# A change to a kernel

A Trainium2 kernel in raw Bass. Each change is traced through the code before it is run; then its result is given, and at the end why.

## The inputs

From the reference program:

~~~python
D_MODEL = 2048
BATCH = 1
SEQ = 256
DEPTH = 2
S5_WIDTH = D_MODEL // 2
S5_GROUP = 16
S5_GROUPS = S5_WIDTH // S5_GROUP
S5_STATE = 64
DA_HEADS = 8
DA_HEAD_DIM = 64
DA_V_DIM = 2 * DA_HEAD_DIM
DA_WIDTH = DA_HEADS * DA_V_DIM
E_IN = 2 * S5_WIDTH + 4 * DA_WIDTH
E_OUT = S5_WIDTH + DA_WIDTH
FOX_HEADS = 16
FOX_HEAD_DIM = D_MODEL // FOX_HEADS
FOX_WIDTH = FOX_HEADS * FOX_HEAD_DIM
O_IN = 4 * FOX_WIDTH + FOX_HEADS
Q_BLOCK = 128
N_EVEN = (DEPTH + 1) // 2
N_ODD = DEPTH // 2
EPS = 1e-6
kernel_name = "hybrid_s5_diffattn_fox_block"
~~~

The reference program's inputs, by name, type and shape:

~~~text
x: float32 [1, 256, 2048]
e_norm: float32 [1, 2048]
e_w_in: float32 [1, 2048, 6144]
e_w_out: float32 [1, 2048, 2048]
s5_lambda_re: float32 [1, 64, 64]
s5_lambda_im: float32 [1, 64, 64]
s5_log_dt: float32 [1, 64]
s5_b_re: float32 [1, 64, 64, 16]
s5_b_im: float32 [1, 64, 64, 16]
s5_c_re: float32 [1, 64, 16, 64]
s5_c_im: float32 [1, 64, 16, 64]
s5_d: float32 [1, 1024]
s5_w_glu: float32 [1, 1024, 1024]
s5_b_glu: float32 [1, 1024]
da_q_norm: float32 [1, 128]
da_k_norm: float32 [1, 128]
da_lambda_q1: float32 [1, 64]
da_lambda_k1: float32 [1, 64]
da_lambda_q2: float32 [1, 64]
da_lambda_k2: float32 [1, 64]
da_out_norm: float32 [1, 128]
o_norm: float32 [1, 2048]
o_w_in: float32 [1, 2048, 8208]
o_b_f: float32 [1, 16]
o_w_out: float32 [1, 2048, 2048]
fox_q_norm: float32 [1, 128]
fox_k_norm: float32 [1, 128]
~~~

## The kernel

This version passes the check below. Parts that the changes do not touch are left out, as marked.

~~~python
from contextlib import ExitStack
import math
import numpy as np
import concourse.bass as bass
from concourse import mybir
F32 = mybir.dt.float32
F32R = mybir.dt.float32r
I32 = mybir.dt.int32
ALU = mybir.AluOpType
ACT = mybir.ActivationFunctionType
AX = mybir.AxisListType
P = 128
T = 256
NT = T // P
D = 2048
KT = D // P
CW = 512
UK = 2
UNITS = KT // UK
RING = 4
LEAD, TLEAD = 3, 2
S5W = 1024
CT = S5W // P
GP = 32
HOP = 4
NCH = T // HOP
TB = 8
TH = TB // 2
DA_PAIRS = 4
FOX_GROUPS = 4
FOX_HEADS = 4
FOX_UNITS = 4 * UNITS
HD = 128
EPS = 1e-6
FAR = 1e30
MAGIC = 1.5 * 2.0 ** 23
TWO_PI = 2.0 * math.pi
PI_A = 6.28125
PI_B = float(np.float32(round((TWO_PI - PI_A) * 2.0 ** 17) / 2.0 ** 17))
PI_C = float(np.float32(TWO_PI - PI_A - PI_B))
SIN_SCALE = 6.283185
CH_S5 = 0
CH_DA = CH_S5 + 2
CH_Z = CH_DA + 2 * DA_PAIRS
CH_GLU = CH_Z + 2
CH_OUT0 = CH_GLU + 1
CH_FOX = CH_OUT0 + D // CW
CH_OUT1 = CH_FOX + 4 * FOX_GROUPS
CH_END = CH_OUT1 + D // CW
FREE_DA = 1
FREE_Z = FREE_DA + DA_PAIRS
FREE_FOX = FREE_Z + 1
FREE_OUT1 = FREE_FOX + 2 * FOX_GROUPS
SCR, CON = 13192, 2246
LAMBDA_INIT = 0.8 - 0.6 * math.exp(-0.3 * 0)
FOX_LINKS, FOX_POOL_LINKS = 12, 4
TAB_SLOT, FAR_SLOT, BA_SLOT = [0, 0], [-6, -4], [-8, -2]
T_SLOT = [-1, -1, -1, -1]
# ... lines 59 to 65 stand in the diff
MIX_SLOT = [2, 5]
PT_SLOT = [4, 6]
PV_SLOT = [5, 8]
YT_SLOT = [8, 13]
V_SLOT, SILU_SLOT = 3, 6
SQUARE_SLOT, SUM_SLOT, NORM_SLOT = [8, 10], [8, 9], [11, 11]
FOX_QKT = {20: 0, 22: 1, 24: 2, 26: 3}
FOX_SC = {21: 0, 23: 1, 25: 2, 27: 3}
FOX_EXP = {22: 0, 24: 1, 26: 2, 28: 3}
FOX_PT = {29: 0, 31: 1}
LATE_PV = {1: 0, 3: 1, 5: 2, 6: 3}
LATE_PT = {2: 2, 4: 3}
LATE_YT = {3: 0, 5: 1, 7: 2, 8: 3}
OUT1_PV = {0: 0, 1: 1, 2: 2, 3: 3}
OUT1_PT = {0: 2, 1: 3}
OUT1_YT = {2: 0, 3: 1, 4: 2, 5: 3}
OUT0_KT = (8, 10, 12, 14, 0, 2, 4, 6)
class Count:
    def __init__(self, sem):
        self.sem, self.base, self.local, self.it, self.per = sem, 0, 0, None, 0
    def enter(self, it, per):
        self.it, self.per, self.local = it, per, 0
    def leave(self, trips):
        assert self.local == self.per, (self.local, self.per)
        self.base += self.per * trips
        self.it, self.local = None, 0
    def inc(self, ins):
        ins.then_inc(self.sem, 1)
        if self.it is None:
            self.base += 1
        else:
            self.local += 1
        return ins
    def value(self):
        return self.base if self.it is None else self.it * self.per + (self.base + self.local)
def build(nc, d, out_dram):
    ctx = ExitStack()
    with ctx:
        def sb(name, shape, dt=F32):
            return ctx.enter_context(nc.sbuf_tensor(name, shape, dt))
        def sem(name):
            return ctx.enter_context(nc.semaphore(name))
        raw = sb("raw", [P, RING, UK * CW])
        wh = sb("wh", [P, RING, UK * CW], F32R)
        wl = sb("wl", [P, RING, UK * CW], F32R)
        xh = sb("xh", [P, KT, T], F32R)
        xl = sb("xl", [P, KT, T], F32R)
        with nc.sbuf_tensor("early", [P, 4, CT * T], F32) as early:
            pass
        yh = sb("yh", [P, KT, T], F32R)
        yl = sb("yl", [P, KT, T], F32R)
        res = sb("res", [P, NT, D])
        uz = sb("uz", [P, KT, T])
        scr = sb("scr", [P, SCR])
        con = sb("con", [P, CON])
        used = {"scr": 0, "con": 0}
        def carve(name, *shape, parts=P):
            buf = scr if name == "scr" else con
            n = int(np.prod(shape))
            at = used[name]
            used[name] += n
            assert used[name] <= (SCR if name == "scr" else CON), (name, used[name])
            v = buf[0:parts, at:at + n]
            if len(shape) == 2:
                v = v.rearrange("p (a b) -> p a b", a=shape[0])
            if len(shape) == 3:
                v = v.rearrange("p (a b c) -> p a b c", a=shape[0], b=shape[1])
            return v
        ident = carve("con", P)
        ones = carve("con", P)
        upto = carve("con", P)
        dist = carve("con", 3 * P)
        mask = carve("con", 3 * P)
        steps = carve("con", NCH)
        later = carve("con", NCH)
        rbc = carve("con", T)
        colp = carve("con", 53)
        lamv = carve("con", 4, 64)
        small = carve("con", 256)
        e_col, o_col, d_col, bg_col = colp[:, 0:16], colp[:, 16:32], colp[:, 32:40], colp[:, 40:48]
# ... lines 146 to 222 left out
        ca_t, *cc = [flat[:, at:at + 640].rearrange("p (i k h) -> p i k h", i=TB, k=5) for at in (3072, 3840, 4480)]
# ... lines 224 to 235 left out
        ca = keep[:, 0:2560].rearrange("p (r i k h) -> p r i (k h)", r=2, i=TB, k=5)
# ... lines 237 to 260 left out
        c_ps_in, bc_b, bc_c, pw_done, zeros = (sem(n) for n in
            ("c_ps_in", "bc_b", "bc_c", "pw_done", "zeros"))
        tab_ang, tab_abs, tab_done = (sem(n) for n in ("tab_ang", "tab_abs", "tab_done"))
        u4_done, slopes = sem("u4_done"), sem("slopes")
        ba_done, cc_done, ca_done, dd_done, steps_done, group_done = (sem(n) for n in
            ("ba_done", "cc_done", "ca_done", "dd_done", "steps_done", "group_done"))
        t_ps, xin_sb, near_ps, near_sb, x_ps, x_read, h_done, y_ps = (sem(n) for n in
            ("t_ps", "xin_sb", "near_ps", "near_sb", "x_ps", "x_read", "h_done", "y_ps"))
        gelu_done, s5_hi, s5_lo, v_out = sem("gelu_done"), sem("s5_hi"), sem("s5_lo"), sem("v_out")
        qk_sq, qk_ss, qk_rn, qk_ready = sem("qk_sq"), sem("qk_ss"), sem("qk_rn"), sem("qk_ready")
# ... lines 271 to 301 left out
        def _(sp):
            def load(c, j, src):
                dst = raw[:, j % RING, :]
                if isinstance(c, int) and (c, j) == (0, 0):
                    sp.dma_start(dst[:, 0:CW], src[:, 0, :]).then_inc(raw_half, 16)
                    sp.dma_start(dst[:, CW:2 * CW], src[:, 1, :]).then_inc(raw_in[0], 32)
                elif len(src.shape) == 3:
                    sp.dma_start(dst.rearrange("p (k n) -> p k n", k=src.shape[1]), src).then_inc(raw_in[j % RING], 32)
                else:
                    dst = dst.rearrange("p (k b n) -> p k b n", k=UK, b=2)
                    for k in range(UK):
                        sp.dma_start(dst[:, k, :, :], src[:, k, :, :]).then_inc(raw_in[j % RING], 16)
# ... lines 314 to 321 left out
            def s5_cols(j):
                if c == 0:
                    q = slice(j * UK * P, (j + 1) * UK * P)
# ... lines 325 to 339 left out
            sp.wait_ge(y_ps, DA_PAIRS)
# ... lines 341 to 358 left out
        def _(pe):
# ... lines 360 to 563 left out
            def s5_near(i, h):
                pe.wait_ge(xin_sb, 4 * i + (3 + h))
                if h == 0:
                    pe.wait_ge(cc_done, 2 * i + 2)
                    pe.wait_ge(dd_done, i + 1)
                o = (xb, yb)[h]
                for e in range(TH):
                    t, at = TH * h + e, e * 64
                    for r in range(2):
                        nc.tensor.matmul(o[0:32, at:at + 64], ba[:, r, t, 0:32],
                                         cc[r][:, t, 0:HOP, :].rearrange("p k h -> p (k h)"), start=r == 0, stop=False)
# ... lines 575 to 595 left out
            def s5_out_y(i, h):
                pe.wait_ge(h_done, 2 * i + (h + 1))
                if h == 0:
                    pe.wait_ge(ca_done, i + 1)
                for e in range(TH):
                    t = TH * h + e
                    for r in range(2):
                        mm = nc.tensor.matmul(xb[:, t * NCH + 1:(t + 1) * NCH], ca[:, r, t, 32:32 + P],
                                              hst[h][:, r, e * NCH:(e + 1) * NCH - 1], start=False, stop=r == 1,
                                              skip_group_check=True)
                if h:
                    mm.then_inc(y_ps, 1)
# ... lines 608 to 794 left out
        def split_hi(act, c, j):
# ... lines 796 to 799 left out
            nc.scalar.activation(wh[:, j % RING, :], raw[:, j % RING, :], ACT.Copy).then_inc(hi_done, 1)
# ... lines 801 to 804 left out
            nc.vector.tensor_tensor(wl[:, j % RING, :], raw[:, j % RING, :],
                                    wh[:, j % RING, :].bitcast(F32), ALU.subtract).then_inc(lo_done, 1)
        @block.scalar
        def _(act):
            link = act_link.inc
            def bc(src, n):
                return src.rearrange("(a n) -> a n", a=1).to_broadcast([P, n])
            act.dma_start(rows_e, d["e_norm"][0].rearrange("(a n) -> a n", n=P)).then_inc(rows_in, 16)
            small = [(rows[at:at + n, :], d[name][0].rearrange("(a n) -> a n", n=P), par_in) for at, name, n in
                     ((0, "o_norm", 16), (16, "s5_d", 8), (24, "s5_b_glu", 8), (32, "da_q_norm", 1),
                      (33, "da_k_norm", 1), (34, "fox_q_norm", 1), (35, "fox_k_norm", 1), (36, "da_out_norm", 1))]
            small += [(lamr_r, d["s5_lambda_re"][0].rearrange("(a b) p -> a (b p)", b=2), par_in),
                      (lami_r, d["s5_lambda_im"][0].rearrange("(a b) p -> a (b p)", b=2), par_in),
                      (ldt_in, d["s5_log_dt"][0].rearrange("(a b) -> a b", b=2), par_in),
                      (bf, bc(d["o_b_f"][0], 16), par_in)]
            matrices = [(b_n[:, at, :, :], d[name][0].rearrange("(a b) p h -> (b p) a h", b=2), s5_in)
                      for at, name in ((0, "s5_b_re"), (1, "s5_b_im"))]
            small += [(lamv[:, k, :], bc(d[name][0], 64), bc_in) for k, name in
                      enumerate(("da_lambda_q1", "da_lambda_k1", "da_lambda_q2", "da_lambda_k2"))]
            matrices += [(c_n[:, at, :, g, :], d[name][0].rearrange("(a b) h p -> (b h) a p", b=8), s5_in)
                      for at, name in ((0, "s5_c_re"), (1, "s5_c_im")) for g in range(2)]
            def tiles_up(b):
                act.wait_ge(tile_ps, b + 1)
                for e in range(2):
                    kt = 2 * b + e
                    nc.scalar.activation(xh[:, kt, :], bank[4 + b % 2][:, e * T:(e + 1) * T],
                                         ACT.Copy, scale=e_col[:, kt:kt + 1]).then_inc(tile_hi, 1)
            def squares(t):
                nc.scalar.activation(junk, res[:, t, :], ACT.Square, accum_out=ssq[:, t:t + 1]).then_inc(ssq_done, 1)
                act.wait_ge(ssq_done, t + 1)
            act.wait_ge(prm_ps, 1)
            nc.scalar.activation(e_col, xb[:, 0:16], ACT.Copy).then_inc(prm_ld, 1)
            act.wait_ge(prm_ld, 1)
            tiles_up(0)
            act.wait_ge(raw_half, 16)
            nc.scalar.activation(wh[:, 0, 0:CW], raw[:, 0, 0:CW], ACT.Copy).then_inc(hi_half, 1)
            act.wait_ge(raw_in[0], 32)
            nc.scalar.activation(wh[:, 0, CW:2 * CW], raw[:, 0, CW:2 * CW], ACT.Copy).then_inc(hi_done, 1)
            tiles_up(1)
            for j in range(1, LEAD):
                split_hi(act, 0, j)
            def chunk_tokens(half, k):
                act.wait_ge(acc_free[half], 2)
                s, q = k // 4, k % 4
                src = uz[32 * q:32 * q + 32, 4 * half:4 * half + 4, :].rearrange("p k (c s) -> p k c s", s=HOP)
                dst = u4[32 * s:32 * s + 32, 16 * half:16 * half + 16, :].rearrange("p (k q) c -> p k q c", q=4)
                ins = nc.scalar.activation(dst[:, :, q, :], src[:, :, :, HOP - 1 - s], ACT.Copy)
                if k == 15:
                    ins.then_inc(u4_done, 1)
            def c_out(k):
                act.wait_ge(c_ps_in, k + 1)
                for g in range(2):
                    at = slice(64 * g, 64 * g + 64)
                    src = bank[4 + k][at, :].rearrange("p (b i g h) -> p b i g h", b=2, g=2, h=16)[:, :, :, g, :]
                    dst = bc_all[at, 2 * (k % 2):2 * (k % 2) + 2, 2 + k // 2, :].rearrange("p b (i h) -> p b i h", h=16)
                    ins = nc.scalar.activation(dst, src, ACT.Copy, scale=1.0 if k < 2 else -1.0)
                ins.then_inc(bc_c, 1)
            def table(k):
                half = slice(TB * k, TB * k + TB)
                act.wait_ge(tab_ang, k + 1)
                nc.scalar.activation(cos_t[:, half, :], sin_t[:, half, :], ACT.Abs).then_inc(tab_abs, 1)
                nc.scalar.activation(sin_t[:, half, :], sin_t[:, half, :], ACT.Sin, scale=SIN_SCALE)
                act.wait_ge(tab_abs, k + 1)
                nc.scalar.activation(cos_t[:, half, :], cos_t[:, half, :], ACT.Sin, scale=-SIN_SCALE, bias=half_pi)\
                    .then_inc(tab_done, 1)
            def s5_turned(i, k):
                act.wait_ge(t_ps, 4 * i + (k + 1))
                if k == 0:
                    act.wait_ge(x_ps, 2 * i)
                nc.scalar.activation(xin[:, 2 * k:2 * k + 2, :, :].rearrange("p i r n -> p (i r n)"), (xb, yb)[k % 2][:, :],
                                     ACT.Copy).then_inc(xin_sb, 1)
            def s5_near(i, h):
                act.wait_ge(near_ps, 2 * i + (h + 1))
                if h == 0:
                    act.wait_ge(y_ps, i) if i else act.wait_ge(zeros, 2)
                    act.wait_ge(group_done, 1)
                src = (xb, yb)[h][0:32, 0:256].rearrange("p (i k c) -> p i k c", i=TH, k=HOP)
                for s in range(HOP):
                    dst = near[32 * s:32 * s + 32, TH * h:TH * h + TH, :].rearrange("p i (k g c) -> p i k g c", k=HOP, g=2)
                    for g in range(2):
# ... lines 885 to 900 stand in the diff
                for q in range(4):
                    dst = uz[32 * q:32 * q + 32, 2 * i:2 * i + 2, :].rearrange("p k (c s) -> p k c s", s=HOP)
                    ins = nc.scalar.activation(dst[:, :, :, k], src[:, :, q, :], ACT.Gelu_apprx_tanh)
                ins.then_inc(gelu_done, 1)
            def s5_high(i):
                act.wait_ge(gelu_done, HOP * i + HOP)
                nc.scalar.activation(yh[:, 2 * i:2 * i + 2, :], uz[:, 2 * i:2 * i + 2, :], ACT.Copy).then_inc(s5_hi, 1)
            def s5(n, s):
                for i in range(DA_PAIRS):
                    at = s5_at(n, s, i)
                    if TAB_SLOT[1] + 1 == at:
                        table(i)
                    for k in range(4):
# ... lines 914 to 921 stand in the diff
                        if GELU_SLOT[k] == at:
                            s5_gelu(i, k)
                    if HIGH_SLOT == at:
                        s5_high(i)
            def params(c, j):
                if (c, j) == (1, 3):
                    act.wait_ge(prm_ps, 2)
                    nc.scalar.activation(colp[:, 16:53], xb[:, 160:197], ACT.Copy).then_inc(prm_ld, 1)
                if (c, j) == (1, 5):
                    act.wait_ge(prm_ang, 1)
                    nc.scalar.activation(prm[3], prm[2], ACT.Exp).then_inc(prm_exp, 1)
                if (c, j) == (1, 6):
                    act.wait_ge(prm_ang, 2)
                    nc.scalar.activation(mag_all, prm[4], ACT.Exp, scale=float(HOP))
                    nc.scalar.activation(prm[9], prm[4], ACT.Exp).then_inc(prm_exp, 1)
                    act.wait_ge(lambda_done, 1)
                    nc.scalar.activation(lt[:, 2:4], lt[:, 0:2], ACT.Exp).then_inc(prm_exp, 1)
                    act.wait_ge(prm_ang, 3)
                    nc.scalar.activation(prm[11], prm[10], ACT.Sin, scale=SIN_SCALE).then_inc(prm_trig, 1)
                    nc.scalar.activation(prm[13], prm[10], ACT.Abs).then_inc(prm_trig, 1)
                    act.wait_ge(prm_trig, 2)
                    nc.scalar.activation(prm[12], prm[13], ACT.Sin, scale=-SIN_SCALE, bias=half_pi).then_inc(prm_trig, 1)
            for c in range(2):
                for j in range(UNITS):
                    if c == 0 and j + TLEAD < UNITS:
                        tiles_up(j + TLEAD)
                    split_hi(act, c, j + LEAD)
                    if c == 0:
                        for dst, src, arrived in small[2 * j:2 * j + 2]:
                            act.dma_start(dst, src).then_inc(arrived, 16)
                        if 5 <= j < 5 + NT:
                            squares(j - 5)
                    else:
                        if j < 6:
                            dst, src, arrived = matrices[j]
                            act.dma_start(dst, src).then_inc(arrived, 16)
                        params(c, j)
                        if j >= 3:
                            for k in (2 * j - 6, 2 * j - 5):
                                chunk_tokens(k // 16, k % 16)
            def setup(s):
                for k in (10 + 2 * s, 11 + 2 * s) if s < 6 else (16 + s,):
                    chunk_tokens(k // 16, k % 16)
                if 4 <= s < 8:
                    c_out(s - 4)
            def gate():
                act.wait_ge(acc_free[1], FREE_FOX + 1)
                nc.scalar.activation(uz[:, CT:2 * CT, :], uz[:, CT:2 * CT, :], ACT.Silu).then_inc(silu_done, 1)
            def qk_out(i):
                act.wait_ge(unit_used, i * (2 * UNITS) + (UNITS * (CH_DA + 1) + 1))
                if not (isinstance(i, int) and i == 0):
                    act.wait_ge(qkt_ps, i * 2)
                nc.scalar.activation(qk[:, 0, :], acc[0][0][:, :], ACT.Copy, scale=r_tok[:, 0:1])
                nc.scalar.activation(qk[:, 1, :], acc[0][1][:, :], ACT.Copy, scale=r_tok[:, 1:2]).then_inc(acc_free[0], 1)
            def qk_square(i, t):
                first = isinstance(i, int) and i == 0
                act.wait_ge(acc_free[0], i + (FREE_DA + 2))
                if t or not first:
                    act.wait_ge(qk_ss, i * NT + t)
                if t == 0 and not first:
                    act.wait_ge(p_ready, i * 2)
                nc.scalar.activation(s_sb[:, 1:4:2, 0:T], qk[:, t, :].rearrange("p (a b) -> p a b", a=2), ACT.Square)\
                    .then_inc(qk_sq, 1)
            def v_out_of(i):
                act.wait_ge(unit_used, i * (2 * UNITS) + (UNITS * (CH_DA + 2) + 1))
                if not (isinstance(i, int) and i == 0):
                    act.wait_ge(y_ready, i * 2 + 1)
                for t in range(NT):
                    ins = nc.scalar.activation(vz[:, t, 0:T], acc[1][t][:, 0:T], ACT.Copy, scale=r_tok[:, t:t + 1])
                ins.then_inc(v_out, 1)
            def z_out(i):
                act.wait_ge(v_out, i + 1)
                for t in range(NT):
                    ins = nc.scalar.activation(vz[:, t, T:2 * T], acc[1][t][:, T:2 * T], ACT.Silu, scale=r_tok[:, t:t + 1])
                ins.then_inc(acc_free[1], 1)
            def qkt_out(a, h):
                act.wait_ge(qkt_ps, head_no(a, h) + 1)
                o = (trb, yb)[h]
                for c in range(2):
                    nc.scalar.activation(s_sb[:, 2 * h + c, 0:T], o[:, 0:T], ACT.Copy, scale=g_half[:, c:c + 1])
                nc.scalar.activation(qkt[:, h, 1, :], o[:, T:2 * T], ACT.Copy, scale=g_qk[0][:, 1:2]).then_inc(qkt_sb, 1)
# ... lines 1003 to 1009 left out
            def pt_out(a, h):
                n = head_no(a, h)
                act.wait_ge(pt_ps, n + 1)
                nc.scalar.activation(p_t[:, h, :], trb[:, 0:3 * P], ACT.Copy).then_inc(pt_sb, 1)
# ... lines 1014 to 1019 left out
            def yt_out(a, h):
# ... lines 1021 to 1023 left out
                nc.scalar.activation(yh[:, bass.ds(kt, 1), :], (trb, scb)[h][:, 0:T].rearrange("p (a t) -> p a t", a=1), ACT.Copy,
# ... lines 1025 to 1059 left out
            def fox_out(i, c):
# ... lines 1061 to 1070 left out
                for t in range(NT):
                    ins = nc.scalar.activation(x[:, t, :], acc[c % 2][t][:, :], ACT.Silu if c == 3 else ACT.Copy,
# ... lines 1073 to 1079 left out
            def fox_cols(i, h):
# ... lines 1081 to 1083 left out
                nc.scalar.activation(cq[:, 2 * (h % 2):2 * (h % 2) + 2].rearrange("p (a b) -> p a b", b=1),
                                     c_sb[:, :, bass.ds(place(act, FOX_HEADS * i + h), 1)], ACT.Copy).then_inc(fox_cq, 1)
            def fox_qkt_out(i, h):
# ... lines 1087 to 1090 left out
                for b in range(2):
                    ins = nc.scalar.activation(qkt[:, h % 2, b, :], trb[:, b * T:(b + 1) * T], ACT.Copy,
# ... lines 1093 to 1101 left out
            def fox_pt_out(i, h):
                act.wait_ge(pt_ps, fox_no(i, h) + 1)
                act.wait_ge(pv_ps, fox_no(i, h) - 1)
                nc.scalar.activation(p_t[:, h % 2, :], trb[:, 0:3 * P], ACT.Copy).then_inc(pt_sb, 1)
            def fox_yt_out(i, h):
                act.wait_ge(yt_ps, fox_no(i, h) + 1)
                kt = place(act, FOX_HEADS * i + h)
                nc.scalar.activation(yh[:, bass.ds(kt, 1), :], xb[:, 0:T].rearrange("p (a t) -> p a t", a=1), ACT.Copy)\
# ... lines 1110 to 1144 left out
            def glu_up(n):
                act.wait_ge(glu_y, n + 1)
                nc.scalar.activation(yh[:, n, :], uz[:, n, :], ACT.Copy).then_inc(glu_hi, 1)
# ... lines 1148 to 1155 left out
            def x1_up(n):
                for e in range(4):
# ... lines 1158 to 1160 left out
                    nc.scalar.activation(xh[:, kt, :], bank[4 + 2 * (n % 2) + e // 2][:, e % 2 * T:(e % 2 + 1) * T],
                                         ACT.Copy, scale=o_col[:, kt:kt + 1]).then_inc(x1_hi, 1)
# ... lines 1163 to 1178 left out
            def side(s):
                if s == 0:
                    x1_up(3)
                if s == 2:
                    act.wait_ge(wf_in, 16)
                    nc.scalar.activation(wf2[:, :, 0:16], wf, ACT.Copy).then_inc(wf_hi, 1)
                if s == 8:
                    act.wait_ge(f_ps, 1)
                    nc.scalar.activation(f_sb, yb[0:32, 0:T], ACT.Copy).then_inc(f_sbuf, 1)
# ... lines 1188 to 1195 left out
                if s == 13:
                    act.wait_ge(c_ps, 1)
                    nc.scalar.activation(c_sb, yb[:, 64:96].rearrange("p (a b) -> p a b", a=2), ACT.Copy).then_inc(c_done, 1)
# ... lines 1199 to 1221 left out
        def _(dve):
            def link(ins):
                dve_link.inc(ins)
                dve.wait_ge(dve_link.sem, dve_link.value())
# ... lines 1226 to 1240 left out
            for half, done, then in ((0, hi_half, lo_half), (1, hi_done, lo_done)):
                at = slice(half * CW, (half + 1) * CW)
# ... lines 1243 to 1328 left out
            def gains():
# ... lines 1330 to 1337 left out
                for c in range(2):
                    rows_of = slice(64 * c, 64 * c + 64)
# ... lines 1340 to 1350 left out
            def angles(k, part):
                batch = slice(TB * k, TB * k + TB)
# ... lines 1353 to 1367 left out
            def s5_far(i, r):
                if r == 0 and i:
                    dve.wait_ge(y_ps, i)
                if r == 0 and not i:
                    dve.wait_ge(bc_c, 4)
                    dve.wait_ge(zeros, 2)
                a_ = slice(TB * i, TB * i + TB)
# ... lines 1375 to 1378 left out
                times(cc[r], r, 0)
                link(times(ca_t, 1 - r, 1))
                flat_of = "p i k h -> p (i k h)"
                v.tensor_tensor(cc[r].rearrange(flat_of), cc[r].rearrange(flat_of), ca_t.rearrange(flat_of),
                                ALU.subtract if r else ALU.add).then_inc(cc_done, 1)
                dve.wait_ge(cc_done, 2 * i + (r + 1))
# ... lines 1385 to 1388 left out
            def s5_powers(i, r):
                a_ = slice(TB * i, TB * i + TB)
# ... lines 1391 to 1396 left out
                if r == 0 and not i:
                    dve.wait_ge(zeros, 1)
                times(ba_t[0], 0, r)
                link(times(ba_t[1], 1, 1 - r))
                for g in range(2):
                    at = slice(64 * g, 64 * g + 64)
# ... lines 1403 to 1414 left out
            def tables_of(i, h):
                at = slice(TB * i + TH * h, TB * i + TH * h + TH)
                return [x[:, at, :].rearrange("p (r i) c -> p r (i c)", r=1).to_broadcast([P, 2, TH * NCH])
                        for x in (cos_t, sin_t)]
            def rotate_in(i, h):
                dve.wait_ge(x_ps, 2 * i + (h + 1))
                if h == 0:
                    dve.wait_ge(tab_done, i + 1)
                    dve.wait_ge(y_ps, i)
                else:
                    dve.wait_ge(near_ps, 2 * i + 2)
                    dve.wait_ge(ca_done, i + 1)
# ... lines 1427 to 1435 left out
            def rotate_out(i, h):
                if h == 0:
                    dve.wait_ge(near_ps, 2 * i + 2)
                    dve.wait_ge(ca_done, i + 1)
# ... lines 1440 to 1450 left out
            def s5_low(i):
                dve.wait_ge(s5_hi, i + 1)
                at = slice(2 * i, 2 * i + 2)
# ... lines 1454 to 1478 left out
            def cols_out(c, at):
                dve.wait_ge(unit_used, UNITS * (c + 1) + 1)
                for half in range(2):
                    o = acc[c % 2][half][:, :].rearrange("p (a t) -> p a t", a=2)
                    ins = v.tensor_tensor(uz[:, at + 2 * half:at + 2 * half + 2, :], o,
# ... lines 1484 to 1709 left out
                    dve.wait_ge(c_done, 2)
                    link(v.tensor_copy(nck[0:16, 0, :], nct))
                    v.tensor_copy(nks[0:16, :], nck[0:16, 0, :].bitcast(F32))
                    v.tensor_tensor(nks[32:48, :], nct, nck[0:16, 0, :].bitcast(F32), ALU.subtract).then_inc(c_split, 1)
                if s == 12:
                    dve.wait_ge(f_ln, 1)
                    link(v.tensor_scalar(ls, ls, 0.0, None, ALU.min))
                    v.tensor_tensor(ls, ls, lsa, ALU.subtract).then_inc(f_ls, 1)
            for s in range(FOX_UNITS):
                split_lo(dve, CH_FOX + s // UNITS, s % UNITS + LEAD)
                fox_early(0, s)
                side(s)
            with dve.Fori(1, FOX_GROUPS) as i:
                dve_link.enter(i - 1, FOX_LINKS)
                for s in range(FOX_UNITS):
                    split_lo(dve, 4 * i + (CH_FOX + s // UNITS), s % UNITS + LEAD)
                    fox_late(i - 1, s, LATE_PV, LATE_YT)
                    fox_early(i, s)
            dve_link.leave(FOX_GROUPS - 1)
            for n in range(4):
                for j in range(UNITS):
                    if UNITS * (CH_OUT1 + n) + j + LEAD < UNITS * CH_END:
                        split_lo(dve, CH_OUT1 + n, j + LEAD)
                    if n == 0:
                        fox_late(FOX_GROUPS - 1, j, OUT1_PV, OUT1_YT)
                if n == 3:
                    dve.wait_ge(first_half, 1)
                else:
                    dve.wait_ge(unit_used, UNITS * (CH_OUT1 + n + 1) + 1)
                if n == 0:
                    dve.wait_ge(x1_kept, 4)
                for t in range(NT):
                    if n == 3 and t == 1:
                        dve.wait_ge(unit_used, UNITS * (CH_OUT1 + n + 1) + 1)
                    at = res[:, t, n * CW:(n + 1) * CW]
                    v.tensor_tensor(at, at, acc[n % 2][t][:, :], ALU.add).then_inc(x1_done, 1)
        @block.gpsimd
        def _(pool):
            g = nc.gpsimd
            def link(ins):
                pool_link.inc(ins)
                pool.wait_ge(pool_link.sem, pool_link.value())
            link(g.memset(ident, 0.0))
            link(g.affine_select(out=ident, in_=ident, compare_op=ALU.not_equal, fill=1.0, base=0,
                                 pattern=[[-1, P]], channel_multiplier=1))
            g.memset(ones, 1.0).then_inc(pool_const, 1)
            link(g.iota(pint.bitcast(I32), pattern=[[0, 1]], base=0, channel_multiplier=1))
            link(g.iota(iot[:, 0:NCH].bitcast(I32), pattern=[[HOP, NCH]], base=0, channel_multiplier=0))
            g.tensor_copy(steps, iot[:, 0:NCH].bitcast(I32)).then_inc(steps_done, 1)
            link(g.memset(later, 1.0))
            link(g.memset(later[:, 0:1], 0.0))
            g.memset(ba, 0.0).then_inc(zeros, 1)
            link(g.iota(iot[:, T:2 * T].bitcast(I32), pattern=[[-1, T]], base=P, channel_multiplier=1))
            link(g.iota(iot[:, 2 * T:2 * T + P].bitcast(I32), pattern=[[-1, P]], base=0, channel_multiplier=1))
            link(g.tensor_copy(dist, iot[:, T:2 * T + P].bitcast(I32)))
            link(g.memset(mask, 0.0))
            link(g.memset(upto, 1.0))
            for o, w, base in ((0, T, P), (T, P, 0)):
                for m, fill in ((dist, FAR), (mask, -FAR)):
                    link(g.affine_select(out=m[:, o:o + w], in_=m[:, o:o + w], compare_op=ALU.is_ge, fill=fill,
                                         base=base, pattern=[[-1, w]], channel_multiplier=1))
            g.affine_select(out=upto, in_=upto, compare_op=ALU.is_ge, fill=0.0,
                            base=0, pattern=[[1, P]], channel_multiplier=-1).then_inc(pool_const, 1)
            pool.wait_ge(ssq_done, 2)
            pool.wait_ge(slopes, 1)
            link(g.tensor_scalar(ssq, ssq, 1.0 / D, EPS, ALU.mult, ALU.add))
            g.tensor_tensor(r_tok, ssq, expo[:, 0:2], ALU.pow).then_inc(r_done, 1)
            def qk_norm(i, t):
                n = CW // 64
                pool.wait_ge(qk_ss, i * NT + (t + 1))
                at = slice(t * n, (t + 1) * n)
                g.tensor_tensor(rnn[:, at], ssn[:, at], expo[:, at], ALU.pow).then_inc(qk_rn, 1)
            def fox_norm(i, b, t):
                m = 4 * (2 * b + t)
                pool.wait_ge(qk_ss, 4 * i + (2 * DA_PAIRS + 2 * b + t + 1))
                link(g.tensor_tensor(rnn[:, m:m + 4], ssn[:, m:m + 4], expo[:, m:m + 4], ALU.pow))
                x = (q_f, k_f)[b][:, t, :].rearrange("p (s e) -> p s e", e=HD)
                rn = rnn[:, m:m + 4].rearrange("p (s e) -> p s e", e=1)
                g.tensor_tensor(x, x, rn.to_broadcast([P, 4, HD]), ALU.mult).then_inc(qk_ready, 1)
            def out_norm(a, h):
# ... lines 1790 to 1795 stand in the diff
                if i < DA_PAIRS:
                    qk_norm(i, 0)
                if i:
# ... lines 1799 to 1804 stand in the diff
            for n in range(4):
                pool.wait_ge(x1_done, 2 * (n + 1))
                for t in range(NT):
                    ins = g.tensor_copy(res[:, t, n * CW:(n + 1) * CW], x1_st[n % 2][:, t, :])
                ins.then_inc(x1_kept, 1)
            pool.wait_ge(r2_sum, 1)
            link(g.tensor_scalar(ssr, ssr, 1.0 / D, EPS, ALU.mult, ALU.add))
            g.tensor_tensor(r2_tok, ssr, expo[:, 0:2], ALU.pow).then_inc(r2_done, 1)
            for b in range(2):
                for t in range(NT):
                    fox_norm(0, b, t)
            with pool.Fori(1, FOX_GROUPS) as i:
                pool_link.enter(i - 1, FOX_POOL_LINKS)
                for b in range(2):
                    for t in range(NT):
                        fox_norm(i, b, t)
            pool_link.leave(FOX_GROUPS - 1)
_INS = ["x", "e_norm", "e_w_in", "e_w_out", "s5_lambda_re", "s5_lambda_im", "s5_log_dt", "s5_b_re", "s5_b_im",
        "s5_c_re", "s5_c_im", "s5_d", "s5_w_glu", "s5_b_glu", "da_q_norm", "da_k_norm", "da_lambda_q1",
        "da_lambda_k1", "da_lambda_q2", "da_lambda_k2", "da_out_norm", "o_norm", "o_w_in", "o_b_f", "o_w_out",
        "fox_q_norm", "fox_k_norm"]
def kernel(**inputs):
    import numpy as _np
    import concourse.bacc as _bacc
    from concourse import mybir as _mybir
    from concourse.bass_utils import run_bass_kernel_spmd as _run
    nc = _bacc.Bacc("TRN2", target_bir_lowering=False, num_devices=1)
    arrays, args = {}, {}
    for name in _INS:
        a = _np.ascontiguousarray(inputs[name])
        arrays[f"in_{name}"] = a
        args[name] = nc.dram_tensor(f"in_{name}", a.shape, _mybir.dt.from_np(a.dtype), kind="ExternalInput").ap()
    out = nc.dram_tensor("out_dram", (1, T, D), F32, kind="ExternalOutput").ap()
    build(nc, args, out)
    r = _run(nc, [arrays], core_ids=[0])
    return r.results[0]["out_dram"]
~~~

## The check

Each version is built for the chip and then run in the instruction-level simulator with its race detector on. The run must end, and the outputs must be finite and agree with the reference within bounds. A version can fail by a data race, a semaphore race, a deadlock, NaN or inf, wrong values, a read of memory that it has not written, or a refusal by the build. The simulator fills memory that was never written with NaN and refuses most reads of bytes that still belong to an earlier tile.

## Change 1, to the kernel above

~~~diff
--- before.py
+++ after.py
@@ -59,7 +59,6 @@
 NEAR_SLOT, HOLD_SLOT, SKIP_SLOT = [-1, 1], 6, -11
 X_SLOT, YN_SLOT, Y_SLOT = [0, 5], 3, [8, 9]
 IN_SLOT, OUT_SLOT = [2, 6], [6, 6]
-PAD_SLOT = [-3, 3]
 GELU_SLOT, HIGH_SLOT = [10, 11, 11, 13], 14
 QKT_SLOT = [-3, -2]
 SC_SLOT = [-1, 0, 2, 3]
@@ -885,16 +884,6 @@
                         ins = nc.scalar.activation(dst[:, :, HOP - 1 - s:HOP, g, :], src[:, :, 0:s + 1, :], ACT.Copy,
                                                    scale=of_group[0:32, g:g + 1])
                 ins.then_inc(near_sb, 1)
-            def s5_pad(i, r):
-                act.wait_ge(cc_done, 2 * i + (r + 1))
-                if r == 0:
-                    act.wait_ge(y_ps, i) if i else act.wait_ge(zeros, 2)
-                for g in range(2):
-                    at = slice(64 * g, 64 * g + 64)
-                    dst = ca[at, r, :, :].rearrange("p i (k h) -> p (i k) h", k=5)[:, :, 16 * g:16 * g + 16]
-                    ins = nc.scalar.activation(dst, cc[r][at].rearrange("p i k h -> p (i k) h"), ACT.Copy)
-                if r:
-                    ins.then_inc(ca_done, 1)
             def s5_gelu(i, k):
                 act.wait_ge(y_ps, i + 1)
                 src = xb[32 * k:32 * k + 32, :].rearrange("p (k q c) -> p k q c", k=2, q=4)
@@ -914,8 +903,6 @@
                         if T_SLOT[k] + 1 == at:
                             s5_turned(i, k)
                     for h in range(2):
-                        if PAD_SLOT[h] == at:
-                            s5_pad(i, h)
                         if NEAR_SLOT[h] + 1 == at:
                             s5_near(i, h)
                     for k in range(HOP):
@@ -1790,6 +1777,19 @@
                 pool.wait_ge(pv_ssq, head_no(a, h) + 1)
                 link(g.tensor_tensor(sso[:, 2 * h:2 * h + 2], sso[:, 2 * h:2 * h + 2], eps, ALU.add))
                 g.tensor_tensor(rno[:, 2 * h:2 * h + 2], sso[:, 2 * h:2 * h + 2], expo[:, 0:2], ALU.pow).then_inc(pv_rn, 1)
+            def s5_pad(i, r):
+                pool.wait_ge(cc_done, 2 * i + (r + 1))
+                if r == 0:
+                    pool.wait_ge(y_ps, i) if i else pool.wait_ge(zeros, 2)
+                for half in range(2):
+                    at = slice(64 * half, 64 * half + 64)
+                    dst = ca[at, r, :, :].rearrange("p i (k h) -> p (i k) h", k=5)[:, :, 16 * half:16 * half + 16]
+                    ins = g.tensor_copy(dst, cc[r][at].rearrange("p i k h -> p (i k) h"))
+                    if r and half:
+                        ins.then_inc(ca_done, 1)
+                        pool.wait_ge(ca_done, i + 1)
+                    else:
+                        link(ins)
             def step(i):
                 if i:
                     out_norm(i - 1, 0)
@@ -1799,6 +1799,8 @@
                     out_norm(i - 1, 1)
                 if i < DA_PAIRS:
                     qk_norm(i, 1)
+                    s5_pad(i, 0)
+                    s5_pad(i, 1)
             g.memset(keep[:, 0:3584], 0.0).then_inc(zeros, 1)
             for i in range(DA_PAIRS + 1):
                 step(i)
~~~

### Trace

1. The diff, hunk by hunk.
 - Hunk 1 deletes `PAD_SLOT = [-3, 3]`.
 - Hunk 2 deletes ScalarE's `s5_pad`: waits on `cc_done`, `y_ps`, `zeros`; reads `cc[r]`, writes `ca`, increments `ca_done`.
 - Hunk 3 deletes its call in `s5`.
 - Hunk 4 adds `s5_pad` on GpSimd, with the same slices and `tensor_copy`, and with `link` or a `ca_done` wait after each copy.
 - Hunk 5 calls `s5_pad(i, 0)` and `s5_pad(i, 1)` in `step(i)` after `qk_norm(i, 1)`, for i < 4.

2. Names. `g = nc.gpsimd` is bound at the top of the Pool block. The old loop variable `g` would have shadowed it; the new one is `half`. `ca`, `cc`, `ca_done`, `cc_done`, `y_ps` and `zeros` are all made in `build`. The printed uses of `PAD_SLOT` are both deleted.

3. Operands. `ca = keep[:, 0:2560]` is 2 × 8 × 5 × 32 = 2560. For one r, (i k) = 40 rows of 32, of which columns 16·half to 16·half+16 are written. `cc[r]` is 640 = 8 × 5 × 16, so the source is 40 × 16. Shapes agree. Partitions are 0:64 and 64:128, taken from dim 0. Is PSUM involved, which GpSimd cannot touch? `cc` is carved from `flat` at 3840 and 4480, past the 2 KiB of a bank, and `ca` from `keep`, which the Pool already memsets. The definitions of `flat` and `keep` are left out, but `keep` is demonstrably writable by Pool, and an offset of 5120 floats exceeds the whole 16 KiB PSUM partition. So both operands are in SBUF.

4. Are the zeros in place before the first pad? Pool issues `g.memset(ba, 0.0).then_inc(zeros, 1)` and later `g.memset(keep[:, 0:3584], 0.0).then_inc(zeros, 1)`. The latter is just before the `step` loop. The Trainium skill warns that consecutive Pool instructions are not a barrier between Q7 cores. Here `s5_pad(0, 0)` waits for `zeros` ≥ 2, which needs both completions. Pad (0, 1) follows it on the same queue, after that wait. Only the copied blocks change; the zero blocks for the other group stay.

5. Is `cc[r]` written before it is read? DVE's `s5_far(i, r)` ends with `.then_inc(cc_done, 1)`, in order r = 0, 1, giving 2i+1 and 2i+2. The pads wait for exactly these: 1 and 2 for i=0, 5 and 6 for i=2, 7 and 8 for i=3.

6. Does `ca_done` cover all four copies? Pad (i, 0) links both copies, each awaited through `pool_link`. Pad (i, 1) links half 0, then half 1 increments `ca_done` and is awaited. So `ca_done` = i+1 comes after all four completions, with one increment per i and four in total. PE waits `ca_done, i + 1` in `s5_out_y(i, 0)`. No increment is shared with another engine. `then_inc` is applied once per instruction: the `else` branch alone calls `link`.

7. Does the link count upset the later loop? Before `pool.Fori`, `Count.it` is None, so each link raises `base`; the three new links per i add 12. `value()` follows `base`, and `enter` resets only `local`. The assertion in `leave` compares `local` with 4 links, from four `fox_norm` calls of one link each. It is unaffected.

8. Overwrite of `ca`. Pad (i, 0) waits `y_ps` ≥ i; `y_ps` rises once per `s5_out_y(i, 1)`, on the last matmul. The Trainium skill states that matmuls complete in program order, so y_ps = i means every read of `ca` by group i−1 ended. Pad (i, 1) has no such wait, but stands later on the same queue. For i=0 there is no earlier reader.

9. Overwrite of `cc`. `s5_far(i+1, 0)` waits `y_ps` ≥ i+1, which PE reaches only after `ca_done` ≥ i+1; that implies the Pool reads finished. `s5_far(i+1, 1)` follows on DVE. `rotate_in(i, 1)` and `rotate_out(i, 0)` explicitly wait `ca_done, i + 1`, so their reuse of that scratch is also held. `rotate_in(i, 0)` lacks the wait; previously pad (i, 1) stood at slot 3 and that rotation at slot 2, so it could not lean on r=1. Could it have leaned on pad (i, 0) having read `cc[0]`? PE's `s5_near` also reads both `cc[r]`, and `rotate_in(i, 0)` does not wait for `near_ps`. A write there into the part of `cc[0]` that `s5_near(i, 1)` reads would already race with PE. The destinations are left out, but this bounds them in part.

10. The r=1 copy moves earlier, from slot 3 to whenever `cc_done` is 2i+2. Does another user hold `ca` in the gap? The region was zeroed by Pool before the loop, so any later user would destroy the zeros. The nearest neighbour is `near`, which fits the remaining 1024 columns.

11. Deadlock. Where does group i lie in time? ACT's first loop covers chunks 0 and 1. `setup` has 16 slots, with `c_out` in 4 to 7, and chunk_tokens(31) at slot 15, so it spans pair 0's two chunks. `s5_far(0, 0)` waits `bc_c` ≥ 4, hence slot −6 corresponds to slot 10 of pair 0; group i's slot 0 is the start of pair i+1. The line of `s5_at` is left out; this is inferred from the waits.
 - Trip 0: Pool does `qk_norm(0, 0)`, `qk_norm(0, 1)` after `qk_ss` ≥ 2, in the second half of pair 0 (`qk_out` waits for chunk 2 to finish). Then pads wait `cc_done` 1 and 2, near slots 10 and 12.
 - Trip 2: `out_norm(1, 0)`, `qk_norm(2, 0)`, `out_norm(1, 1)`, `qk_norm(2, 1)`, then pads needing `y_ps` ≥ 2. That is group 1's y at slot 9 of pair 2, whose `ca_done` ≥ 2 came from step 1, already past.
 - Trip 3 is alike, with `cc_done` 8. Step 4 only does `out_norm(3, ·)`.
 The cycle to fear is `qk_norm(i, 1)` waiting on DVE while DVE waits `ca_done` i+1. DVE's first such wait is group i's slot 6 of pair i+1, after pair i's norms. In the other direction, `out_norm(i, 0)` is now behind pad (i, 1), which needs only `s5_far(i, 1)` in pair i; the pair's PV comes in pair i+1. No cycle appears.

12. What did ACT lose? The deleted waits were `cc_done` 2i+1 and 2i+2, `y_ps` i, and `zeros` 2. ACT's `s5_near` h=0 repeats `y_ps, i` or `zeros, 2`, and also waits `near_ps`, for which PE waited `cc_done` 2i+2. `s5_gelu` waits `y_ps, i + 1`. `s5_turned` waits `t_ps` and `x_ps, 2 * i`. `table(i)` has `tab_ang`.

13. Neighbours on Pool. `qk_norm` writes `rnn`, `out_norm` writes `sso`/`rno`; neither touches `ca` or `cc`. Each new copy is awaited before the next Pool instruction. DVE and GpSimd may block each other on the shared SBUF ports, but the Trainium skill gives that as a lock held for one instruction, so it only costs time.

14. Weighing. No fault was reached. The riskiest new access is Pool's read of `cc[1]` against DVE's reuse of that scratch. It closes at `dve.wait_ge(ca_done, i + 1)` in `rotate_in`/`rotate_out`, and at `y_ps` for the next `s5_far`. The leftover risk is a cycle through the omitted slot arithmetic, or an ordering ACT's deleted waits gave to a hidden alias. The forecast is that the version passes.

Verdict before the run: it passes the check (chance of passing: 90 in 100).

### Result

The version passed the check. It also gave the right result on a Trainium2 chip.

## Why change 1 passed

A near version failed with a data race:

~~~text
RaceCondition: Serialization hazard (Pool instruction with Q7 core 4 reading SBUF partitions 64-79 then Pool instruction with Q7 core 0 reading SBUF partitions 64-79): the earlier instruction is Pool instruction #29 and engine Pool is only synchronized with Pool instructions through #27 when the current instruction issues; two Q7 cores both reading, or both writing, the same 16 SBUF partitions at the same time can corrupt data and hang the Pool engine (seen on trn2 hardware). Make the Pool engine wait for the earlier instruction's completion before it issues the current one.
Earlier instruction:
[cut]
~~~

From that version to this one:

~~~diff
--- before.py
+++ after.py
@@ -1786,6 +1786,9 @@
                     dst = ca[at, r, :, :].rearrange("p i (k h) -> p (i k) h", k=5)[:, :, 16 * half:16 * half + 16]
                     ins = g.tensor_copy(dst, cc[r][at].rearrange("p i k h -> p (i k) h"))
-                if r:
-                    ins.then_inc(ca_done, 1)
+                    if r and half:
+                        ins.then_inc(ca_done, 1)
+                        pool.wait_ge(ca_done, i + 1)
+                    else:
+                        link(ins)
             def step(i):
                 if i:
~~~

The riskiest place is the copy with `half = 1` in `s5_pad`. Its operands start at partition 64, so core 0 serves partitions 64-79. A Pool instruction starting at partition 0 and spanning 128 partitions gives those partitions to core 4.

The near version let that copy issue with no completion wait. The message names core 4 reading 64-79 in instruction #29, then core 0 reading 64-79, with Pool synchronized only through #27. The `half = 0` copy covers 64 partitions and uses cores 0 to 3, so it cannot be #29. The likely pair is `qk_norm(0, 1)` and the `half = 1` copy: `wait_ge(zeros, 2)` covers the `keep` memset but neither `qk_norm`.

Here `link(ins)` awaits the `half = 0` copy. The Trainium skill's GPSIMD page says completion needs all eight cores, idle ones included, so core 4 has then finished the earlier instruction. After each `half = 1` copy, `link` or `pool.wait_ge(ca_done, i + 1)` protects the next instruction starting at 0. Before the change these copies ran on ScalarE, so this shift of cores did not arise from them.

The deciding rule, two cores reading the same 16 partitions at once, comes from the message; that no barrier separates consecutive Pool instructions comes from the skill page. This version also gave the right result on the chip.

The trace in hindsight. The forecast was right. Step 13 came nearest: "Each new copy is awaited before the next Pool instruction" is the protecting fact. It tested only whether buffers overlap and did not ask which core serves partition 64 under each operand start, so the main risk closed without being named. Step 4 cited the missing barrier between cores but applied it only to the memset. Recounted: three links per group, 12 in all; the pads wait for `cc_done` 5 and 6 at i=2, and 7 and 8 at i=3. Steps 9 to 12 leaned on left-out destinations, slot arithmetic or scratch aliases; the pass shows no cycle or race there in the check.

To carry over. When work moves to GpSimd with operands starting at a partition other than 0, work out which core serves each 16 partitions in it and its neighbours, and check for a completion wait wherever that assignment changes, even if both only read.
